# A change to a kernel

A Trainium2 kernel in raw Bass. Each change is traced through the code before it is run; then its result is given, and at the end why.

## The inputs

From the reference program:

~~~python
D_MODEL = 1024
BATCH = 1
SEQ = 256
DEPTH = 2
CHUNK = 64
N_MIXERS = 2
N_LAYERS_A = (DEPTH + 1) // 2
N_LAYERS_B = DEPTH // 2
SGU_BLOCK = 128
SGU_WIDTH = 2 * D_MODEL
SGU_GROUPS = 16
SGU_GROUP_DIM = SGU_WIDTH // SGU_GROUPS
RWKV_HEAD_DIM = 64
RWKV_HEADS = D_MODEL // RWKV_HEAD_DIM
DECAY_LORA = 64
AAA_LORA = 64
MV_LORA = 32
GATE_LORA = 128
FFN_HIDDEN = 4 * D_MODEL
RMS_EPS = 1e-6
LN_EPS = 1e-5
GN_EPS = 64e-5
DEPTH_2 = 1
ATTN_HEADS = 8
HEAD_DIM = 64
ATTN_WIDTH = ATTN_HEADS * HEAD_DIM
Q_BLOCK = 128
POOL_WINDOWS = (2, 4, 8, 16)
POOL_GROUPS = len(POOL_WINDOWS)
POOL_WIDTH = D_MODEL - ATTN_WIDTH
POOL_GROUP_DIM = POOL_WIDTH // POOL_GROUPS
IN_WIDTH = 3 * ATTN_WIDTH + ATTN_HEADS + POOL_WIDTH
N_EXPERT_GROUPS = 4
EXPERTS_PER_GROUP = 8
TOP_K_EXPERT = 2
D_EXPERT = 256
N_MOD = 6
EPS = 1e-6
NEG_INF = -1e30
FGATE_BIAS_INIT = 3.0
_drawn_inputs = setup_inputs
def setup_inputs(seed=0):
    out = dict(first_inputs(seed))
    for name, value in second_inputs(seed + 1).items():
        if name != "x":
            out[name + "_2"] = value
    return out
def setup_inputs(seed=0):
    import zlib
    import numpy as np
    out = dict(_drawn_inputs(seed))
    spreads = {}
    factors = {'sgu_b_in': 4.034,
     'sgu_ln_g': 3.485,
     'sgu_ln_b': 6.029,
     'rwkv_w_lora_a': 8.0,
     'rwkv_w_lora_b': 8.0,
     'rwkv_a0': 3.892,
     'rwkv_k_k': 4.035,
     'rwkv_k_a': 3.482,
     'rwkv_ln_g': 4.721,
     'rwkv_ln_b': 7.67,
     'norm_mix_g_2': 8.0,
     'norm_ffn_g_2': 4.723,
     'norm_final_g_2': 8.534,
     'b_fgate_2': 37.508,
     'pool_scale_2': 2.828,
     'b_router_group_2': 8.0,
     'b_router_expert_2': 8.0}
    for name, (base, spread) in spreads.items():
        noise = np.random.default_rng([zlib.crc32(name.encode()), seed]).standard_normal(out[name].shape)
        drawn = base * np.exp(spread * noise) if base else spread * noise
        out[name] = __import__('jax').numpy.asarray(drawn.astype(out[name].dtype))
    for name, factor in factors.items():
        out[name] = (out[name] * factor).astype(out[name].dtype)
    return out
~~~

## The kernel

This version passes the check below. Parts that the changes do not touch are left out, as marked.

~~~python
from contextlib import ExitStack
import numpy as np
import concourse.bass as bass
from concourse import mybir
F32 = mybir.dt.float32
F32R = mybir.dt.float32r
ALU = mybir.AluOpType
ACT = mybir.ActivationFunctionType
AX = mybir.AxisListType
P = 128
SEQ, D = 256, 1024
TT = SEQ // P
KT = D // P
# ... lines 14 to 16 left out
HEADS, HD = 16, 64
CH = 64
NCH = SEQ // CH
AH = 8
AW = AH * HD
PG = 4
# ... lines 23 to 35 left out
AHEAD = 3
SLOT = 2048
STAGES = [("sgu_v", 8), ("sgu_u", 8), ("sgu_out", 8), ("ffn0", 32), ("rwkv_k", 4), ("rwkv_r", 4),
          ("rwkv_v", 4), ("rwkv_o", 4), ("ffn1", 32), ("in2", 8), ("out2", 4)]
FIRST, PIECES = {}, 0
for _name, _count in STAGES:
    FIRST[_name] = PIECES
# ... lines 43 to 53 left out
CST, NCST = {}, 0
for _name, _count in CONSTS:
    CST[_name] = NCST
# ... lines 57 to 77 left out
    half = np.arange(P)[:, None] // HD
# ... lines 79 to 84 left out
def pool_matrices():
    out = np.zeros((PG, SEQ, SEQ), np.float32)
# ... lines 87 to 91 left out
    return np.ascontiguousarray(out.reshape(PG, TT, P, SEQ).transpose(2, 1, 0, 3))
def attention_constants():
    t, s = np.arange(P)[:, None], np.arange(P)[None, :]
    diag = np.where(s <= t, 0.0, NEG)
# ... lines 96 to 108 stand in the diff
          "rwkv_g_lora_a", "rwkv_g_lora_b", "final_norm_g", "norm_final_g_2",
          "b_ada_2"]
def build(nc, a, out):
    with ExitStack() as ctx:
        sems = {}
        def sem(name):
            if name not in sems:
                sems[name] = ctx.enter_context(nc.semaphore(name))
            return sems[name]
# ... lines 118 to 127 left out
        X = sb("X", TT * D)
        arena_at = where[0]
        arena = sb("arena", 11 * SLOT + SLOT // 2)
        cst = sb("cst", NCST)
# ... lines 132 to 136 left out
        zeros, zero_cols = zeros_bf[:, :], zeros_bf[:, 0:1].to_broadcast([P, 512])
        assert where[0] <= nc.sbuf_usable_end, where[0]
        Xv = X[:, :].rearrange("p (t d) -> p t d", t=TT)
        def slot(i, n=1):
            return arena[:, i * SLOT:(i + n) * SLOT]
        def slot_r(name, i, cols, skip=0):
            return sb(name, cols, F32R, at=arena_at + 4 * (i * SLOT + skip))
        def tiles(ap, k=KT):
            return ap.rearrange("p (k t) -> p k t", k=k)
# ... lines 146 to 148 left out
        def colv(name, j):
            return col[:, COL[name] + j:COL[name] + j + 1]
        ident = cc("ident")
# ... lines 152 to 161 left out
        gst = small[:, 128:224]
# ... lines 163 to 166 left out
        HhT, HlT = tiles(Hh[:, :]), tiles(Hl[:, :])
# ... lines 168 to 196 left out
        MASKED = {"Arb": (r_Arb, "incl_upper", 8), "Aak": (r_Aak, "strict_upper", 16), "Ark": (r_Ark, "incl_upper", 16)}
        MATRIX_STEPS = [("M", 0, 0), ("B", 0, 2), ("M", 1, 6), ("B", 1, 0), ("K", 0, 4), ("K", 1, 0)]
# ... lines 199 to 202 left out
        NR = NG + EXPERTS
        W_SMALL = KT * AH + KT * NR + PG * P
        B_SMALL = AH + NR
        s_w = slot(1)[:, 0:W_SMALL]
        s_b = slot(1)[:, W_SMALL:W_SMALL + B_SMALL]
# ... lines 208 to 210 left out
        w_pool = s_w[:, KT * (AH + NR):].rearrange("p (g n) -> p g n", g=PG)
        causal = s_c[:, 0:3 * P]
        cum = s_c[:, 3 * P:3 * P + TT * SEQ].rearrange("p (t n) -> p t n", t=TT)
        f_cols = s_c[:, 3 * P + TT * SEQ:]
# ... lines 215 to 219 left out
        finrow_first, finrow = arena[:, 11 * SLOT:11 * SLOT + D], slot(10)[:, 0:D]
        scaled_x = tiles(slot(9), TT)
        rstd_first = scr[:, 80:82]
        ss_first, std_first, eps_first = scr[:, 82:84], scr[:, 84:86], scr[:, 86:88]
# ... lines 224 to 239 stand in the diff
        iota = small[:, 384:640]
        slots12 = scr[:, 0:4].rearrange("p (w t) -> p w t", w=2)
        wslot = scr[:, 128:132].rearrange("p (b n) -> p b n", b=2)
        G12 = slot(8)[:, 0:4 * QUAD].rearrange("p (w t n) -> p w t n", w=2, t=TT)
        Gw = [slot(8)[:, (4 + 2 * b) * QUAD:(6 + 2 * b) * QUAD] for b in range(2)]
        token_weight = [arena[:, 11 * SLOT + 204 + 2 * w:11 * SLOT + 206 + 2 * w] for w in range(2)]
        Grs = [slot_r(f"Gr{b}", 9, TT * QUAD, TT * QUAD * b) for b in range(2)]
        GrT = [tiles(g[:, :], TT) for g in Grs]
        scatter = [slot_r(f"scatter{b}", 9, TT * QUAD, TT * QUAD * (b + 2)) for b in range(2)]
        picked = [tiles(slot(4 + b)) for b in range(2)]
# ... lines 250 to 264 left out
        C2h, C2l = slot_r("C2h", 8, SLOT), slot_r("C2l", 9, SLOT)
        C2hT, C2lT = tiles(C2h[:, :]), tiles(C2l[:, :])
        ro = arena[:, 11 * SLOT:11 * SLOT + D]
        ps = ctx.enter_context(nc.psum_tensor("ps", [P, 8, 512], F32))
# ... lines 269 to 277 left out
        hi_done, lo_done, used = sem("hi_done"), sem("lo_done"), sem("pieces_done")
# ... lines 279 to 300 left out
        def _(sp):
            def load(n, src, i=None, k=KT, per=0):
                if i is not None:
                    sp.wait_ge(lo_done, i * per + (n - RING + 1))
                elif n >= RING:
                    sp.wait_ge(*low_of(n - RING))
                sp.dma_start(piece(raw, n, k), src).then_inc(raw_in[n % RING], 16)
            sp.dma_start(Xv[:, 0, :], a["x"][0][0:P, :]).then_inc(sem("x_in0"), 16)
            sp.dma_start(ident, a["consts"][:, CST["ident"]:CST["ident"] + P]).then_inc(sem("ident_in"), 16)
# ... lines 310 to 364 left out
                ada_loads(1, i)
            w = krows(a["w_in_2"][0])
            for c in range(8):
# ... lines 368 to 378 stand in the diff
            def pair_loads(v, b, gate_up_free, down_free):
                sp.wait_ge(sem("gate_up_mm"), gate_up_free)
                for j in range(2):
                    for s_ in range(2):
                        expert_part(j, b + s_, v[s_])
                sp.wait_ge(sem("down_mm"), down_free)
                for s_ in range(2):
                    expert_part(2, b + s_, v[s_])
            for b in range(4):
                for j in range(3):
# ... lines 389 to 391 left out
                    else:
                        sp.wait_ge(used, PIECES - RING + n % RING + 1)
# ... lines 394 to 411 left out
        def _(pool):
            def lo(n, i=None):
                pool.wait_ge(hi_done, n + 1 if i is None else i * RING + (n + 1))
                pool.tensor_tensor(wlo[n % RING][:, :], raw[n % RING][:, :],
                                   whi[n % RING][:, :].bitcast(F32), ALU.subtract).then_inc(lo_done, 1)
# ... lines 417 to 422 left out
            pool.wait_ge(used, FIRST["rwkv_o"])
            for ap, odd in ((r_X, 1), (r_Y, 0)):
                pool.tensor_copy(ap.rearrange("p t h (s two) -> p (t h) s two", two=2)[:, :, :, odd],
                                 cc("ident64").rearrange("p (s two) -> p s two", two=2)[:, :, odd].unsqueeze(1
                                 ).to_broadcast([P, TT * HEADS, CH // 2])).then_inc(sem("Q_zero"), 1)
            for lv in range(1, 5):
                pool.memset(r_Q[lv].rearrange("p t h s -> p (t h s)"), 0.0).then_inc(sem("Q_zero"), 1)
            for name in ("Arb", "Aak", "Ark"):
                dst, mask, copied = MASKED[name]
# ... lines 432 to 445 left out
        def _(act):
            def hi(n, i=0, per=0):
                if isinstance(i, int):
                    n += per * i
                    if n >= PIECES:
                        return
                    act.wait_ge(raw_in[n % RING], 16 * (n // RING + 1))
                    if n >= RING:
                        act.wait_ge(used, n - RING + 1)
                else:
                    act.wait_ge(raw_in[n % RING], i * (16 * per // RING) + 16 * (n // RING + 1))
                    act.wait_ge(used, i * per + (n - RING + 1))
                act.activation(whi[n % RING][:, :], raw[n % RING][:, :], ACT.Copy).then_inc(hi_done, 1)
# ... lines 459 to 462 left out
                        act.wait_ge(sem("zeros"), 1)
# ... lines 464 to 480 left out
            act.wait_ge(sem("zeros"), 1)
# ... lines 482 to 553 left out
            def rwkv():
# ... lines 555 to 617 left out
                for q in range(4):
                    act.activation(r_ktm[:, q // 2, by_heads(q), :], turned(4 + q).rearrange("p (h s) -> p h s", h=8),
                                   ACT.Copy).then_inc(sem("turned"), 1)
                for q in range(4):
                    act.activation(r_AU[:, q // 2, by_heads(q), 0, :], turned(8 + q).rearrange("p (h s) -> p h s", h=8),
                                   ACT.Copy).then_inc(sem("turned"), 1)
# ... lines 624 to 626 left out
                for q in range(4):
                    src = turned(16 + q).rearrange("p (f n) -> p f n", f=2)
# ... lines 629 to 631 left out
                for q in range(4):
                    act.activation(r_AU[:, q // 2, by_heads(q), 1, :], turned(20 + q).rearrange("p (h s) -> p h s", h=8),
                                   ACT.Copy).then_inc(sem("turned"), 1)
# ... lines 635 to 642 left out
                for b in range(4):
# ... lines 644 to 646 left out
                    act.activation(gst[:, 32 + 8 * b:40 + 8 * b], gst[:, 64 + 8 * b:72 + 8 * b], ACT.Sqrt, bias=gn_eps,
                                   scale=1.0 / HD).then_inc(sem("gn_std"), 1)
# ... lines 649 to 655 left out
            def gates_and_mixer():
# ... lines 657 to 661 left out
                for t in range(TT):
                    act.wait_ge(x_part, 4 * 3 + 2 * t + 2)
                    act.activation(tiles(slot(4), 2)[:, t, :], Xv[:, t, :], ACT.Square, scale=D ** -0.5,
                                   accum_out=ss_first[:, t:t + 1]).then_inc(sem("norm_ss"), 1)
# ... lines 666 to 668 left out
                for t in range(TT):
                    act.wait_ge(sem("scaled_x"), t + 1)
                    act.activation(tiles(slot(4), 2)[:, t, :], scaled_x[:, t, :], ACT.Square, scale=D ** -0.5,
                                   accum_out=ss[:, t:t + 1]).then_inc(sem("norm_ss"), 1)
                    act.wait_ge(sem("norm_ss"), TT * nth(4) + t - 1)
                    act.wait_ge(sem("eps_first"), t + 1)
                    act.activation(std[:, t:t + 1], ss[:, t:t + 1], ACT.Sqrt, bias=eps_first[:, t:t + 1]
                                   ).then_inc(sem("norm_std"), 1)
                act.wait_ge(sem("modcol"), 2)
# ... lines 678 to 709 stand in the diff
                gains(5, r_h, lambda j: gain2[:, 8 + j:9 + j], lambda j: modcol[:, 24 + j:25 + j])
                act.wait_ge(sem("norm_xn"), TT * 6)
                for t in range(TT):
                    act.activation(tiles(XhT[:, t, :]), by_rows(t), ACT.Copy, scale=rstd[:, t:t + 1]
                                   ).then_inc(sem("x_hi"), 1)
                act.dma_start(finrow, a["norm_final_g_2"].unsqueeze(0).to_broadcast([P, D])
                              ).then_inc(sem("fin_in"), 16)
                act.wait_ge(sem("ro_logits"), 1)
                act.activation(ro[:, 72:80], ro[:, 72:80], ACT.Exp).then_inc(sem("ro_exp"), 1)
                act.wait_ge(sem("ro_logits"), 2)
                act.activation(ro[:, 200:202], ro[:, 200:202], ACT.Exp).then_inc(sem("ro_exp"), 1)
# ... lines 721 to 729 left out
                def two_quads(i):
                    for q in range(2):
                        for pr in range(2):
# ... lines 733 to 740 left out
                            for half in range(2):
                                ins = act.activation(Yh[:, 512 * half:512 * (half + 1)], ps[:, 4 + half, :], ACT.Copy,
                                                     scale=wslot[:, q, pr:pr + 1])
# ... lines 744 to 759 left out
        def _(dve):
            chained = [0]
            chain = sem("dve_chain")
            def do(ins):
                chained[0] += 1
                ins.then_inc(chain, 1)
            def settle():
                dve.wait_ge(chain, chained[0])
# ... lines 768 to 789 left out
            dve.memset(zeros, 0.0).then_inc(sem("zeros"), 1)
# ... lines 791 to 933 left out
            def rwkv():
# ... lines 935 to 1021 left out
                            do(dve.tensor_tensor(r_M[:, t, g::2, :], src[g], wide(cc("strict_lower")), ALU.mult))
# ... lines 1023 to 1116 left out
                for b in range(4):
                    group = slice(8 * b, 8 * (b + 1))
                    dve.wait_ge(sem("y_sq"), b + 1)
                    dve.tensor_reduce(var[:, group], eight(r_sq, b), AX.X, ALU.add).then_inc(sem("gn_var"), 1)
# ... lines 1121 to 1125 left out
                def gated(q):
# ... lines 1127 to 1132 left out
                    dve.tensor_tensor(src, src, r_gT[:, 2 * q:2 * q + 2, :], ALU.mult).then_inc(sem("y_gated"), 1)
                def low(q):
                    dve.wait_ge(sem("y_hi"), q + 1)
                    dve.tensor_tensor(ClT[:, 2 * q:2 * q + 2, :], ps[:, 4 + q, :].rearrange("p (f n) -> p f n", f=2),
                                      ChT[:, 2 * q:2 * q + 2, :].bitcast(F32), ALU.subtract).then_inc(sem("rwkv_T"), 1)
# ... lines 1138 to 1160 left out
            def gated_add(m, done, before, last):
                tmp = tiles(slot(7 if m else 4), 4)
                for b in range(4):
                    if m == 0 and b < 3:
                        dve.wait_ge(acc_done, before + b + 1)
                    else:
                        dve.wait_ge(done, last if m == 0 else b + 1)
# ... lines 1168 to 1171 left out
            def mixer2():
# ... lines 1173 to 1180 left out
                do(dve.reciprocal(rstd_first, std_first))
                modulation(1)
                scales(4)
                for j in range(KT):
# ... lines 1185 to 1187 left out
                    settle()
                    dve.tensor_tensor(HlT[:, j, :], r_h[:, j, :], HhT[:, j, :].bitcast(F32), ALU.subtract
                                      ).then_inc(sem("norm_h"), 1)
# ... lines 1191 to 1272 stand in the diff
                scales(5)
                logits = ro[:, 0:72].rearrange("p (t n) -> p t n", t=TT)
                lg, le = logits[:, :, 0:NG], logits[:, :, NG:].rearrange("p t (g e) -> p t g e", g=NG)
# ... lines 1276 to 1300 left out
                dve.tensor_tensor(gexp, lg, spread(gmax, NG), ALU.subtract).then_inc(sem("ro_logits"), 1)
# ... lines 1302 to 1312 left out
                dve.tensor_tensor(e2, m2, m1, ALU.subtract).then_inc(sem("ro_logits"), 1)
# ... lines 1314 to 1451 left out
            def transposed_split(name, dh, dl):
                for q in range(4):
                    dve.wait_ge(sem(f"{name}_tp"), q + 1)
                    both = slice(2 * q, 2 * q + 2)
                    src = ps[:, 4 + q, :].rearrange("p (f t) -> p f t", f=2)
                    do(dve.tensor_copy(dh[:, both, :], src))
                    settle()
                    dve.tensor_tensor(dl[:, both, :], src, dh[:, both, :].bitcast(F32),
                                      ALU.subtract).then_inc(sem(f"{name}_T"), 1)
# ... lines 1461 to 1466 left out
        def _(pe):
# ... lines 1468 to 1471 left out
            def have(n, i=None, per=0):
                if i is None:
                    pe.wait_ge(*low_of(n))
                else:
                    pe.wait_ge(lo_done, i * per + (n + 1))
                return n
            def feature_tiles(n, bank, xh, xl, wait_k=None):
                wh, wl = piece(whi, n, KT), piece(wlo, n, KT)
                for f in range(2):
                    for k in range(KT):
                        if wait_k and f == 0:
                            wait_k(k)
                        c = slice(P * f, P * (f + 1))
# ... lines 1485 to 1493 stand in the diff
                        c = slice(P * t, P * (t + 1))
# ... lines 1495 to 1503 stand in the diff
                            w = slice(512 * half, 512 * (half + 1))
                            ins = mm3(ps[:, 2 * t + half, :], xh[:, k, c], xl[:, k, c], wh[:, k, w], wl[:, k, w],
                                      first and k == 0, last and k == 1)
                        if 2 * t + half == 3:
                            ins.then_inc(used, 1)
                        elif mark:
                            ins.then_inc(acc_done, 1)
# ... lines 1511 to 1523 left out
            pe.wait_ge(sem("zeros"), 1)
            h_ready = norm(0)
            for c in range(8):
# ... lines 1527 to 1529 left out
                token_tiles(n, 2 * (c // 2 % 2), HhT, HlT, c % 2, h_ready if c < 2 else None).then_inc(used, 1)
            for c in range(8):
# ... lines 1532 to 1534 left out
                feature_tiles(n, 4 + c % 4, HhT, HlT).then_inc(used, 1)
# ... lines 1536 to 1887 left out
            def mixer2():
# ... lines 1889 to 1897 left out
                h_ready = norm(4)
                def f_gate():
                    pe.wait_ge(sem("small_in"), 48)
                    pe.wait_ge(sem("gates_done"), 1)
                    for t in range(TT):
                        for k in range(KT):
# ... lines 1904 to 1982 stand in the diff
                for t in range(TT):
                    for k in range(KT):
# ... lines 1985 to 1989 left out
                for t in range(TT):
                    for s_ in range(TT):
# ... lines 1992 to 2013 left out
                def scatter_add(buf, pair, finish=False):
                    for t in range(TT):
                        w = scatter[buf][:, SEQ * pair + P * t:SEQ * pair + P * (t + 1)]
                        for half in range(2):
                            h = slice(512 * half, 512 * (half + 1))
                            pe.matmul(ps[:, 2 * t + half, :], w, Yh[:, h], start=False, stop=False,
                                      skip_group_check=True)
                            pe.matmul(ps[:, 2 * t + half, :], w, Yl[:, h], start=False, stop=False,
                                      skip_group_check=True)
                            if finish:
                                pe.matmul(ps[:, 2 * t + half, :], zeros, zero_cols, start=False, stop=True,
                                          skip_group_check=True).then_inc(sem("moe_done"), 1)
# ... lines 2026 to 2092 left out
    def columns(v):
        return np.asarray(v, np.float32).reshape(-1, P).T
# ... lines 2095 to 2130 left out
~~~

## The check

Each version is built for the chip and then run in the instruction-level simulator with its race detector on. The run must end, and the outputs must be finite and agree with the reference within bounds. A version can fail by a data race, a semaphore race, a deadlock, NaN or inf, wrong values, a read of memory that it has not written, or a refusal by the build. The simulator fills memory that was never written with NaN and refuses most reads of bytes that still belong to an earlier tile.

## Change 1, to the kernel above

~~~diff
--- before.py
+++ after.py
@@ -96,13 +96,17 @@
     mask = np.concatenate([diag, np.zeros((P, P)), diag], 1)
     cum = (np.arange(SEQ)[:, None] <= np.arange(SEQ)[None, :]) * 1.0
     cum = cum.reshape(TT, P, SEQ).transpose(1, 0, 2).reshape(P, TT * SEQ)
-    rows = np.zeros((P, 2 + AH))
-    rows[AH:2 * AH, 0] = 1.0
-    rows[0:AH, 1] = 1.0
-    for h in range(AH):
-        rows[h, 2 + h] = rows[AH + h, 2 + h] = 1.0
+    rows = np.zeros((P, 2 + AH // 2))
+    for odd in range(2):
+        base = HD * odd
+        rows[base + AH:base + 2 * AH, 0] = 1.0
+        rows[base:base + AH, 1] = 1.0
+        for j in range(AH // 2):
+            h = 2 * j + odd
+            rows[base + h, 2 + j] = rows[base + AH + h, 2 + j] = 1.0
     return np.concatenate([mask, cum, rows], 1).astype(np.float32)
-ATTC = 3 * P + TT * SEQ + 2 + AH
+ATTC = 3 * P + TT * SEQ + 2 + AH // 2
+FR = HD + 2 * AH
 DIRECT = ["x", "ffn_w1", "ffn_w2", "sgu_w_in", "sgu_b_in", "sgu_b_s", "sgu_w_out", "rwkv_w_rkv",
           "rwkv_w_o", "w_ada_2", "w_in_2", "w_out_2", "w_expert_gate_2", "w_expert_up_2",
           "w_expert_down_2", "rwkv_w_lora_a", "rwkv_w_lora_b", "rwkv_a_lora_a", "rwkv_a_lora_b",
@@ -224,16 +228,23 @@
         qT, kT = tiles(slot(5)[:, 0:1024], 4), tiles(slot(5)[:, 1024:2048], 4)
         vtm, utm = tiles(slot(6)[:, 0:1024], TT), tiles(slot(6)[:, 1024:2048], TT)
         poolm = slot(7).rearrange("p (t g n) -> p t g n", t=TT, g=PG)
-        lf2 = arena[:, 11 * SLOT:11 * SLOT + 64].rearrange("p (t n) -> p t n", t=TT)
-        f_tmp = arena[:, 11 * SLOT + 64:11 * SLOT + 128]
-        f_a = arena[0:2 * AH, 11 * SLOT + 128:11 * SLOT + 384]
-        f_b = arena[0:2 * AH, 11 * SLOT + 384:11 * SLOT + 640]
-        f_bh = tiles(slot(4), AH)[0:2 * AH]
-        prob = slot(2)[:, 0:6 * P].rearrange("p (b n) -> p b n", b=2)
-        probT = slot(3)[:, 0:6 * P].rearrange("p (b n) -> p b n", b=2)
-        pdiff = slot(2)[:, 1024:1536].rearrange("p (b n) -> p b n", b=2)
-        pmix = slot(3)[:, 1024:1536].rearrange("p (b n) -> p b n", b=2)
-        att_stat = gst[:, 0:8].rearrange("p (b n) -> p b n", b=2)
+        f_at = 11 * SLOT
+        lf2 = arena[:, f_at:f_at + TT * 2 * FR].rearrange("p (t n) -> p t n", t=TT)
+        f_tmp = arena[:, f_at + 320:f_at + 336]
+        f_a = arena[0:FR, f_at + 384:f_at + 640]
+        f_b = arena[0:FR, f_at + 640:f_at + 896]
+        f_bh = tiles(slot(4)[:, 0:4 * SEQ], 4)[0:FR]
+        prob_at = CST["strict_lower"]
+        def prob(h):
+            if h // 2 % 2 == 0:
+                return slot(8)[:, 384 * (h % 2):384 * (h % 2 + 1)]
+            return cst[:, prob_at + 384 * (h % 2):prob_at + 384 * (h % 2 + 1)]
+        def probT(h):
+            place, n = (slot(0), h) if h < 5 else (slot(9), h - 5) if h < 7 else (slot(4)[:, 1024:SLOT], 0)
+            return place[:, 384 * n:384 * (n + 1)]
+        pdiff = slot(4)[:, 1408:1920].rearrange("p (b n) -> p b n", b=2)
+        att_max, att_sum = gst[:, 0:2 * AH], gst[:, 2 * AH:4 * AH].rearrange("p (t h) -> p t h", t=TT)
+        att_out = tiles(slot(5)[:, 0:1024], TT)
         moe_index = nc.alloc_sbuf_tensor_at("moe_index", [P, EXTRA + 1], mybir.dt.int32, offset=where[0])
         where[0] += 64
         assert where[0] <= nc.sbuf_usable_end, where[0]
@@ -368,11 +379,12 @@
                 if c < 4:
                     load(FIRST["in2"] + c, w[:, :, 256 * c:256 * (c + 1)])
                 else:
-                    at = 512 * (c // 2) + (AH if c >= 6 else 0)
+                    at = 3 * 512 + AH if c < 6 else 2 * 512
                     load(FIRST["in2"] + c, w[:, 4 * (c % 2):4 * (c % 2) + 4, at:at + 512], k=4)
             w = krows(a["w_out_2"][0])
             for c in range(4):
-                load(FIRST["out2"] + c, w[:, 2 * c:2 * c + 2, :], k=2)
+                k = (2 * c + KT // 2) % KT
+                load(FIRST["out2"] + c, w[:, k:k + 2, :], k=2)
             def expert_part(j, b, v):
                 sp.dma_start(w_e[b][j][:, :].rearrange("p (o n) -> p o n", o=1), w_expert[j][:, bass.ds(v, 1), :]
                              ).then_inc(sem(f"w_in{b // 2}{j}"), 16)
@@ -678,32 +690,54 @@
                 gains(4, HhT, lambda j: gain2[:, j:j + 1], lambda j: modcol[:, j:j + 1])
                 act.wait_ge(sem("gate_mm"), 9)
                 act.dma_start(slot(7), a["pool_matrices"]).then_inc(sem("pool_in"), 16)
-                for c in range(8):
-                    act.wait_ge(used, FIRST["in2"] + c + 1)
-                    if c < 4:
-                        act.activation((qT if c < 2 else kT)[:, 2 * (c % 2):2 * (c % 2) + 2, :],
-                                       ps[:, 4 + c, :].rearrange("p (f n) -> p f n", f=2), ACT.Copy,
-                                       scale=HD ** -0.5 if c < 2 else 1.0).then_inc(sem("in2_copied"), 1)
-                    elif c % 2:
-                        for t in range(TT):
-                            act.activation((vtm if c < 6 else utm)[:, t, :], ps[:, c - 1 + t, :], ACT.Copy
-                                           ).then_inc(sem("in2_copied"), 1)
-                    hi(FIRST["in2"] + c + AHEAD)
-                    if c == 3:
-                        fl = f_tmp[:, 16:32].rearrange("p (t n) -> p t n", t=TT)
+                IN, OUT = FIRST["in2"], FIRST["out2"]
+                fl = f_tmp.rearrange("p (t n) -> p t n", t=TT)
+                for c in range(4):
+                    act.wait_ge(used, IN + c + 1)
+                    act.activation((qT if c < 2 else kT)[:, 2 * (c % 2):2 * (c % 2) + 2, :],
+                                   ps[:, 4 + c, :].rearrange("p (f n) -> p f n", f=2), ACT.Copy,
+                                   scale=HD ** -0.5 if c < 2 else 1.0).then_inc(sem("in2_copied"), 1)
+                    hi(IN + c + AHEAD)
+                    if c == 0:
                         act.wait_ge(sem("f_negabs"), 1)
                         act.activation(fl, fl, ACT.Exp).then_inc(sem("f_ln"), 1)
                         act.wait_ge(sem("f_ln"), 1)
                         act.activation(fl, fl, ACT.Ln, bias=1.0).then_inc(sem("f_ln"), 1)
-                for h in range(AH):
-                    st = att_stat[:, h % 2, :]
-                    act.wait_ge(sem("att_max"), h + 1)
-                    p_ = prob[:, h % 2, :]
-                    act.activation(p_[:, 0:P], p_[:, 0:P], ACT.Exp, bias=st[:, 0:1], accum_out=st[:, 2:3])
-                    act.activation(p_[:, P:3 * P], p_[:, P:3 * P], ACT.Exp, bias=st[:, 1:2],
-                                   accum_out=st[:, 3:4]).then_inc(sem("att_exp"), 1)
-                for c in range(4):
-                    hi(FIRST["out2"] + c + AHEAD)
+                def exponentials(p):
+                    for h in (2 * p, 2 * p + 1):
+                        act.wait_ge(sem("att_max"), h + 1)
+                        for t, at in ((0, slice(0, P)), (1, slice(P, 3 * P))):
+                            ins = act.activation(prob(h)[:, at], ps[:, 2 * (p % 2) + h % 2, at], ACT.Exp,
+                                                 bias=att_max[:, 2 * h + t:2 * h + t + 1],
+                                                 accum_out=att_sum[:, t, h:h + 1])
+                        ins.then_inc(sem("att_exp"), 1)
+                def token_copies(dst, first):
+                    for t in range(TT):
+                        act.activation(dst[:, t, :], ps[:, first + t, :], ACT.Copy).then_inc(sem("in2_copied"), 1)
+                def pool_high(g):
+                    act.wait_ge(sem("pmix_mm"), g + 1)
+                    act.activation(C2hT[:, 4 + g, :], ps[:, 6 + g % 2, SEQ:2 * SEQ], ACT.Copy, scale=colv("pool_scale", g)
+                                   ).then_inc(sem("c2_hi"), 1)
+                exponentials(0)
+                hi(IN + 7)
+                exponentials(1)
+                act.wait_ge(used, IN + 6)
+                token_copies(utm, 6)
+                exponentials(2)
+                hi(OUT)
+                exponentials(3)
+                hi(OUT + 1)
+                pool_high(0)
+                pool_high(1)
+                act.wait_ge(used, IN + 8)
+                token_copies(vtm, 4)
+                pool_high(2)
+                pool_high(3)
+                hi(OUT + 2)
+                hi(OUT + 3)
+                for j in range(2):
+                    act.wait_ge(sem("att_tp"), j + 1)
+                    act.activation(C2h[:, 512 * j:512 * (j + 1)], ps[:, 6 + j, :], ACT.Copy).then_inc(sem("c2_hi"), 1)
             def moe():
                 act.dma_start(iota, a["iota"]).then_inc(sem("iota_in"), 16)
                 squares(5, 5)
@@ -1191,82 +1225,93 @@
                 gate_rows()
                 for t in range(TT):
                     do(dve.tensor_scalar(Xv[:, t, :], scaled_x[:, t, :], rstd_first[:, t:t + 1], None, ALU.mult))
-                z = f_tmp[:, 0:16].rearrange("p (t n) -> p t n", t=TT)
-                e = f_tmp[:, 16:32].rearrange("p (t n) -> p t n", t=TT)
+                z = ps[:, 3, 0:16].rearrange("p (t n) -> p t n", t=TT)
+                e = f_tmp.rearrange("p (t n) -> p t n", t=TT)
                 dve.wait_ge(sem("small_in"), 48)
+                do(dve.memset(lf2, 0.0))
                 dve.wait_ge(sem("f_mm"), 1)
-                do(dve.memset(lf2, 0.0))
-                do(dve.tensor_tensor(z, ps[:, 3, 0:16].rearrange("p (t n) -> p t n", t=TT),
-                                     s_b[:, 0:AH].unsqueeze(1).to_broadcast([P, TT, AH]), ALU.add))
+                do(dve.tensor_tensor(z, z, s_b[:, 0:AH].unsqueeze(1).to_broadcast([P, TT, AH]), ALU.add))
                 settle()
                 do(dve.tensor_scalar(e, z, -1.0, None, ALU.mult))
                 settle()
-                dve.tensor_tensor(e, e, z, ALU.min).then_inc(sem("f_negabs"), 1)
+                dve.tensor_tensor(e, z, e, ALU.min).then_inc(sem("f_negabs"), 1)
+                dve.wait_ge(sem("f_negabs"), 1)
                 do(dve.tensor_scalar(z, z, 0.0, None, ALU.min))
                 settle()
                 dve.wait_ge(sem("f_ln"), 2)
-                do(dve.tensor_tensor(lf2[:, :, 0:AH], z, e, ALU.subtract))
-                dve.tensor_tensor(lf2[:, :, 24:32], e, z, ALU.subtract).then_inc(sem("f_log"), 1)
+                for odd in range(2):
+                    at = HD * odd
+                    do(dve.tensor_tensor(lf2[:, :, at:at + AH], z, e, ALU.subtract))
+                    at = FR + HD * odd + AH
+                    ins = dve.scalar_tensor_tensor(lf2[:, :, at:at + AH], z, -1.0, e, ALU.mult, ALU.add)
+                    if odd == 0:
+                        do(ins)
+                settle()
+                ins.then_inc(sem("f_log"), 1)
                 dve.wait_ge(sem("F_mm"), 1)
-                do(dve.tensor_scalar(f_a, ps[0:16, 3, 0:SEQ], f_cols[0:16, 0:1], None, ALU.add))
-                do(dve.tensor_scalar(f_b, ps[0:16, 2, 0:SEQ], f_cols[0:16, 1:2], None, ALU.add))
-                settle()
-                for h in range(AH):
-                    ins = dve.tensor_scalar(f_bh[:, h, :], f_b, f_cols[0:16, 2 + h:3 + h], None, ALU.mult)
+                do(dve.tensor_scalar(f_a, ps[0:FR, 3, 0:SEQ], f_cols[0:FR, 0:1], None, ALU.add))
+                do(dve.tensor_scalar(f_b, ps[0:FR, 2, 0:SEQ], f_cols[0:FR, 1:2], None, ALU.add))
+                settle()
+                for j in range(AH // 2):
+                    ins = dve.tensor_scalar(f_bh[:, j, :], f_b, f_cols[0:FR, 2 + j:3 + j], None, ALU.mult)
                 ins.then_inc(sem("f_log"), 1)
-                for g in range(PG):
+                def maxima(p):
+                    for h in (2 * p, 2 * p + 1):
+                        score = ps[:, 2 * (p % 2) + h % 2, 0:3 * P]
+                        dve.wait_ge(sem("score_mm"), p + 1)
+                        do(dve.tensor_tensor(score, score, causal, ALU.add))
+                        settle()
+                        do(dve.tensor_reduce(att_max[:, 2 * h:2 * h + 1], score[:, 0:P], AX.X, ALU.max, negate=True))
+                        settle()
+                        dve.tensor_reduce(att_max[:, 2 * h + 1:2 * h + 2], score[:, P:3 * P], AX.X, ALU.max, negate=True
+                                          ).then_inc(sem("att_max"), 1)
+                def transposed(p):
+                    dve.wait_ge(sem("probT_mm"), p + 1)
+                    for h in (2 * p, 2 * p + 1):
+                        ins = dve.tensor_copy(probT(h), ps[:, 2 * (p % 2) + h % 2, 0:3 * P])
+                        if h % 2 == 0:
+                            do(ins)
+                    ins.then_inc(sem("probT"), 1)
+                def difference(g):
                     dve.wait_ge(sem("pool_mm"), g + 1)
                     if g >= 2:
                         dve.wait_ge(sem("pmix_mm"), g - 1)
-                    dve.tensor_copy(pdiff[:, g % 2, :], ps[:, 4 + g % 2, 0:SEQ]).then_inc(sem("pdiff"), 1)
-                    dve.wait_ge(sem("pmix_mm"), g + 1)
-                    do(dve.tensor_scalar(pmix[:, g % 2, :], ps[:, 6 + g % 2, 0:SEQ], colv("pool_scale", g), None,
-                                         ALU.mult))
-                    settle()
-                    do(dve.tensor_copy(C2hT[:, 4 + g, :], pmix[:, g % 2, :]))
-                    settle()
-                    dve.tensor_tensor(C2lT[:, 4 + g, :], pmix[:, g % 2, :], C2hT[:, 4 + g, :].bitcast(F32),
-                                      ALU.subtract).then_inc(sem("pool_done"), 1)
-                def softmax_in(h):
-                    p_, st = prob[:, h % 2, :], att_stat[:, h % 2, :]
-                    dve.wait_ge(sem("score_mm"), h + 1)
-                    if h >= 2:
-                        dve.wait_ge(sem("probT_mm"), h - 1)
-                    do(dve.tensor_tensor(p_, ps[:, h % 2, 0:3 * P], causal, ALU.add))
-                    settle()
-                    do(dve.tensor_tensor(p_, ps[:, 2 + h % 2, 0:3 * P], p_, ALU.add))
-                    settle()
-                    do(dve.tensor_reduce(st[:, 0:1], p_[:, 0:P], AX.X, ALU.max, negate=True))
-                    dve.tensor_reduce(st[:, 1:2], p_[:, P:3 * P], AX.X, ALU.max, negate=True
-                                      ).then_inc(sem("att_max"), 1)
-                def softmax_scale(h):
-                    p_, st = prob[:, h % 2, :], att_stat[:, h % 2, :]
-                    dve.wait_ge(sem("att_exp"), h + 1)
-                    do(dve.reciprocal(st[:, 2:4], st[:, 2:4]))
-                    settle()
-                    do(dve.tensor_scalar(p_[:, 0:P], p_[:, 0:P], st[:, 2:3], None, ALU.mult))
-                    dve.tensor_scalar(p_[:, P:3 * P], p_[:, P:3 * P], st[:, 3:4], None, ALU.mult
-                                      ).then_inc(sem("prob"), 1)
-                def softmax_out(h):
-                    dve.wait_ge(sem("probT_mm"), h + 1)
-                    if h >= 2:
-                        dve.wait_ge(sem("av_mm"), h - 1)
-                    dve.tensor_copy(probT[:, h % 2, :], ps[:, 4 + h % 2, 0:3 * P]).then_inc(sem("probT"), 1)
-                    if h % 2:
-                        dve.wait_ge(sem("av_mm"), h + 1)
-                        j = h // 2
-                        src = ps[:, 6 + j % 2, 0:SEQ]
-                        do(dve.tensor_copy(C2hT[:, j, :], src))
-                        settle()
-                        dve.tensor_tensor(C2lT[:, j, :], src, C2hT[:, j, :].bitcast(F32),
-                                          ALU.subtract).then_inc(sem("att_done"), 1)
-                dve.wait_ge(sem("pool_done"), PG)
-                softmax_in(0)
-                for h in range(AH):
-                    softmax_scale(h)
-                    if h + 1 < AH:
-                        softmax_in(h + 1)
-                    softmax_out(h)
+                    dve.tensor_copy(pdiff[:, g % 2, :], ps[:, 6 + g % 2, 0:SEQ]).then_inc(sem("pdiff"), 1)
+                def pool_low(g):
+                    dve.wait_ge(sem("c2_hi"), g + 1)
+                    dve.scalar_tensor_tensor(C2lT[:, 4 + g, :], ps[:, 6 + g % 2, SEQ:2 * SEQ], colv("pool_scale", g),
+                                             C2hT[:, 4 + g, :].bitcast(F32), ALU.mult, ALU.subtract
+                                             ).then_inc(sem("c2_lo"), 1)
+                settle()
+                maxima(0)
+                maxima(1)
+                transposed(0)
+                maxima(2)
+                transposed(1)
+                maxima(3)
+                transposed(2)
+                difference(0)
+                difference(1)
+                transposed(3)
+                pool_low(0)
+                pool_low(1)
+                difference(2)
+                difference(3)
+                pool_low(2)
+                pool_low(3)
+                dve.wait_ge(sem("att_exp"), AH)
+                do(dve.reciprocal(att_sum, att_sum))
+                settle()
+                for t in range(TT):
+                    dve.wait_ge(sem("av_mm"), t + 1)
+                    dve.tensor_tensor(att_out[:, t, :].rearrange("p (h s) -> p h s", h=AH),
+                                      ps[:, 4 + t, :].rearrange("p (h s) -> p h s", h=AH),
+                                      att_sum[:, t, :].unsqueeze(2).to_broadcast([P, AH, HD]), ALU.mult
+                                      ).then_inc(sem("att_scaled"), 1)
+                for j in range(2):
+                    dve.wait_ge(sem("c2_hi"), 4 + j + 1)
+                    dve.tensor_tensor(C2l[:, 512 * j:512 * (j + 1)], ps[:, 6 + j, :], C2h[:, 512 * j:512 * (j + 1)].bitcast(F32),
+                                      ALU.subtract).then_inc(sem("c2_lo"), 1)
                 settle()
                 gated_add(0, used, ACC_BEFORE["out2"], PIECES)
             def moe():
@@ -1485,9 +1530,9 @@
                         ins = mm3(ps[:, bank, 256 * f:256 * (f + 1)], wh[:, k, c], wl[:, k, c],
                                   xh[:, k, :], xl[:, k, :], k == 0, k == KT - 1)
                 return ins
-            def token_tiles(n, bank, xh, xl, half, wait_k=None):
+            def token_tiles(n, bank, xh, xl, half, wait_k=None, ts=range(TT)):
                 wh, wl = piece(whi, n, 4), piece(wlo, n, 4)
-                for t in range(TT):
+                for t in ts:
                     for k in range(4):
                         if wait_k and t == 0:
                             wait_k(4 * half + k)
@@ -1495,9 +1540,9 @@
                         ins = mm3(ps[:, bank + t, :], xh[:, 4 * half + k, c], xl[:, 4 * half + k, c],
                                   wh[:, k, :], wl[:, k, :], half == 0 and k == 0, half == 1 and k == 3)
                 return ins
-            def accumulate(n, xh, xl, first, last, mark=False):
+            def accumulate(n, xh, xl, first, last, mark=False, ts=range(TT)):
                 wh, wl = piece(whi, n, 2), piece(wlo, n, 2)
-                for t in range(TT):
+                for t in ts:
                     for half in range(2):
                         for k in range(2):
                             c = slice(P * t, P * (t + 1))
@@ -1904,79 +1949,122 @@
                             ins = pe.matmul(ps[:, 3, AH * t:AH * (t + 1)], r_h[:, k, P * t:P * (t + 1)], w_f[:, k, :],
                                             start=k == 0, stop=k == KT - 1)
                     ins.then_inc(sem("f_mm"), 1)
-                for c in range(8):
-                    n = have(FIRST["in2"] + c)
-                    if c < 4:
-                        feature_tiles(n, 4 + c, HhT, HlT, h_ready if c == 0 else None).then_inc(used, 1)
-                    else:
-                        pe.wait_ge(sem("in2_copied"), 2 * (c // 2) - 2)
-                        token_tiles(n, 4 + 2 * (c // 2 % 2), HhT, HlT, c % 2).then_inc(used, 1)
-                    if c == 0:
-                        f_gate()
-                    if c == 5:
-                        pe.wait_ge(sem("f_log"), 1)
-                        for b, at in ((3, 0), (2, 16)):
-                            for t in range(TT):
-                                ins = pe.matmul(ps[0:16, b, 0:SEQ], lf2[:, t, at:at + 16], cum[:, t, :],
-                                                start=t == 0, stop=t == TT - 1)
-                        ins.then_inc(sem("F_mm"), 1)
-                pe.wait_ge(sem("in2_copied"), 8)
-                pe.wait_ge(sem("pool_in"), 16)
+                def scores(p):
+                    if p >= 2:
+                        pe.wait_ge(sem("probT"), p - 1)
+                    pe.wait_ge(sem("in2_copied"), 3 if p < 2 else 4)
+                    blocks = ((slice(0, P), 0, P), (slice(P, 3 * P), 1, SEQ))
+                    for o, t, s_ in blocks:
+                        tok = slice(P * t, P * (t + 1))
+                        for odd in range(2):
+                            f = slice(HD * odd, HD * (odd + 1))
+                            pe.matmul(ps[:, 2 * (p % 2) + odd, o], qT[f, p, tok], kT[f, p, 0:s_], start=o.start == 0,
+                                      stop=False, skip_group_check=True)
+                    for o, t, s_ in blocks:
+                        tok = slice(P * t, P * (t + 1))
+                        for odd in range(2):
+                            f = slice(HD * odd, HD * odd + 2 * AH)
+                            ins = pe.matmul(ps[:, 2 * (p % 2) + odd, o], f_a[f, tok], f_bh[f, p, 0:s_], start=False,
+                                            stop=True, skip_group_check=True)
+                    ins.then_inc(sem("score_mm"), 1)
+                def prob_transposes(p):
+                    pe.wait_ge(sem("att_exp"), 2 * p + 2)
+                    for h in (2 * p, 2 * p + 1):
+                        for b in range(3):
+                            ins = pe.transpose(ps[:, 2 * (p % 2) + h % 2, P * b:P * (b + 1)], prob(h)[:, P * b:P * (b + 1)],
+                                               ident)
+                    ins.then_inc(sem("probT_mm"), 1)
                 def pool_mean(g):
+                    if g >= 2:
+                        pe.wait_ge(sem("c2_lo"), g - 1)
                     for t in range(TT):
-                        ins = pe.matmul(ps[:, 4 + g % 2, 0:SEQ], utm[:, t, P * g:P * (g + 1)], poolm[:, t, g, :],
+                        ins = pe.matmul(ps[:, 6 + g % 2, 0:SEQ], utm[:, t, P * g:P * (g + 1)], poolm[:, t, g, :],
                                         start=t == 0, stop=t == TT - 1)
                     ins.then_inc(sem("pool_mm"), 1)
                 def pool_mix(g):
                     pe.wait_ge(sem("pdiff"), g + 1)
-                    pe.matmul(ps[:, 6 + g % 2, 0:SEQ], w_pool[:, g, :], pdiff[:, g % 2, :],
+                    pe.matmul(ps[:, 6 + g % 2, SEQ:2 * SEQ], w_pool[:, g, :], pdiff[:, g % 2, :],
                               start=True, stop=True).then_inc(sem("pmix_mm"), 1)
+                def weighted_values():
+                    pe.wait_ge(sem("in2_copied"), 8)
+                    pe.wait_ge(sem("probT"), 4)
+                    for t in range(TT):
+                        for h in range(AH):
+                            o = ps[:, 4 + t, HD * h:HD * (h + 1)]
+                            for b in range(t + 1):
+                                ins = pe.matmul(o, probT(h)[:, P * (t + b):P * (t + b + 1)], vtm[:, b, HD * h:HD * (h + 1)],
+                                                start=b == 0, stop=b == t)
+                        ins.then_inc(sem("av_mm"), 1)
+                def out_transposes():
+                    for t in range(TT):
+                        pe.wait_ge(sem("att_scaled"), t + 1)
+                        if t == 0:
+                            pe.wait_ge(sem("c2_lo"), 4)
+                        for j in range(4):
+                            ins = pe.transpose(ps[:, 6 + j // 2, SEQ * (j % 2) + P * t:SEQ * (j % 2) + P * (t + 1)],
+                                               att_out[:, t, P * j:P * (j + 1)], ident)
+                            if t == TT - 1 and j % 2:
+                                ins.then_inc(sem("att_tp"), 1)
+                for c in range(4):
+                    n = have(FIRST["in2"] + c)
+                    feature_tiles(n, 4 + c, HhT, HlT, h_ready if c == 0 else None).then_inc(used, 1)
+                    if c == 0:
+                        f_gate()
+                    if c == 2:
+                        pe.wait_ge(sem("f_log"), 1)
+                        for b, at in ((3, 0), (2, FR)):
+                            for t in range(TT):
+                                ins = pe.matmul(ps[0:FR, b, 0:SEQ], lf2[:, t, at:at + FR], cum[:, t, :],
+                                                start=t == 0, stop=t == TT - 1)
+                        ins.then_inc(sem("F_mm"), 1)
+                def columns(c, t):
+                    n = have(FIRST["in2"] + c)
+                    ins = token_tiles(n, 6 if c < 6 else 4, HhT, HlT, c % 2, None, (t,))
+                    if t == 1:
+                        ins.then_inc(used, 1)
+                pe.wait_ge(sem("f_log"), 2)
+                scores(0)
+                pe.wait_ge(sem("in2_copied"), 4)
+                columns(4, 0)
+                scores(1)
+                columns(4, 1)
+                prob_transposes(0)
+                columns(5, 0)
+                scores(2)
+                columns(5, 1)
+                prob_transposes(1)
+                columns(6, 0)
+                scores(3)
+                columns(6, 1)
+                prob_transposes(2)
+                pe.wait_ge(sem("in2_copied"), 6)
+                pe.wait_ge(sem("pool_in"), 16)
                 pool_mean(0)
                 pool_mean(1)
-                for g in range(PG):
-                    if g >= 2:
-                        pe.wait_ge(sem("pool_done"), g - 1)
-                    pool_mix(g)
-                    if g + 2 < PG:
-                        pool_mean(g + 2)
-                pe.wait_ge(sem("f_log"), 2)
-                def scores(h):
-                    f, j = slice(HD * (h % 2), HD * (h % 2 + 1)), h // 2
-                    if h >= 2:
-                        pe.wait_ge(sem("att_max"), h - 1)
-                    for o, t, s_ in ((slice(0, P), 0, P), (slice(P, 3 * P), 1, SEQ)):
-                        tok = slice(P * t, P * (t + 1))
-                        pe.matmul(ps[:, h % 2, o], qT[f, j, tok], kT[f, j, 0:s_], start=True, stop=True)
-                    for o, t, s_ in ((slice(0, P), 0, P), (slice(P, 3 * P), 1, SEQ)):
-                        tok = slice(P * t, P * (t + 1))
-                        ins = pe.matmul(ps[:, 2 + h % 2, o], f_a[:, tok], f_bh[:, h, 0:s_], start=True, stop=True)
-                    ins.then_inc(sem("score_mm"), 1)
-                pe.wait_ge(sem("pool_done"), PG)
-                scores(0)
-                scores(1)
-                for h in range(AH):
-                    pe.wait_ge(sem("prob"), h + 1)
-                    if h >= 2:
-                        pe.wait_ge(sem("probT"), h - 1)
-                    for b in range(3):
-                        ins = pe.transpose(ps[:, 4 + h % 2, P * b:P * (b + 1)], prob[:, h % 2, P * b:P * (b + 1)], ident)
-                    ins.then_inc(sem("probT_mm"), 1)
-                    if h + 2 < AH:
-                        scores(h + 2)
-                    pe.wait_ge(sem("probT"), h + 1)
-                    j, f = h // 2, slice(HD * (h % 2), HD * (h % 2 + 1))
-                    if j >= 2:
-                        pe.wait_ge(sem("att_done"), j - 1)
-                    V = [vtm[:, t, HD * h:HD * (h + 1)] for t in range(TT)]
-                    o, pT = ps[f, 6 + j % 2, 0:SEQ], probT[:, h % 2, :]
-                    pe.matmul(o[:, 0:P], V[0], pT[:, 0:P], start=True, stop=True)
-                    pe.matmul(o[:, P:SEQ], V[0], pT[:, P:2 * P], start=True, stop=False)
-                    pe.matmul(o[:, P:SEQ], V[1], pT[:, 2 * P:3 * P], start=False, stop=True).then_inc(sem("av_mm"), 1)
-                for c in range(4):
+                columns(7, 0)
+                prob_transposes(3)
+                pool_mix(0)
+                pool_mix(1)
+                columns(7, 1)
+                pool_mean(2)
+                pool_mean(3)
+                pe.wait_ge(sem("probT"), 4)
+                def project(c, ts=range(TT)):
                     n = have(FIRST["out2"] + c)
-                    if c < 2:
-                        pe.wait_ge(sem("att_done"), 4)
-                    accumulate(n, C2hT[:, 2 * c:2 * c + 2, :], C2lT[:, 2 * c:2 * c + 2, :], c == 0, c == 3, c == 3)
+                    k = (2 * c + KT // 2) % KT
+                    if c != 1 or 0 in ts:
+                        pe.wait_ge(sem("c2_lo"), (2, 4, 5, 6)[c])
+                    accumulate(n, C2hT[:, k:k + 2, :], C2lT[:, k:k + 2, :], c == 0, c == 3, c == 3, ts)
+                project(0, (0,))
+                pool_mix(2)
+                pool_mix(3)
+                project(0, (1,))
+                weighted_values()
+                project(1, (0,))
+                out_transposes()
+                project(1, (1,))
+                project(2)
+                project(3)
             def moe():
                 norm(5)
                 pe.wait_ge(sem("norm_hi"), 4 * 6)
~~~

### Trace

1. Hunks in order.
- Constants: `rows` becomes [128, 6], with bands at partitions 0–15 and 64–79; `ATTC` shrinks by 4; `FR` = 80.
- Views: `lf2` grows and `f_tmp`, `f_a`, `f_b` move within the arena tail; `f_bh` has 4 tiles; `prob` uses slot 8 or `cst`; `probT` uses slots 0, 9, 4; `pdiff` is in slot 4; `att_out` is in slot 5.
- SP: column order of in2 pieces 4–7 and row order of out2 pieces.
- ACT: Exp straight from PSUM, pool high parts, copies, `hi` calls; semaphores `c2_hi`, `att_tp`.
- DVE: gate in PSUM bank 3, `maxima`, `transposed`, `difference`, `pool_low`, final scaling; `c2_lo`, `att_scaled`.
- PE: `ts` arguments, interleaved schedule, banks 0–7.

2. Arena tail. `lf2` takes 2·160 = 320 columns, `f_tmp` 320–335, `f_a` 384–639, `f_b` 640–895. The tail has 1024, so they are disjoint and inside. `dve.memset(lf2, 0.0)` now precedes `wait_ge(sem("f_mm"), 1)`. Could it overwrite `finrow_first`? The preceding loop reads `scaled_x`, the row's product, to write `Xv`; that product must already exist. Its producer is left out.

3. Forget-gate arithmetic. `z` is `ps[:, 3, 0:16]`. Every tensor op has one PSUM input plus SBUF (`s_b`, `e`), which the Trainium skill's PSUM page allows, and writes are fp32. `e = min(z, -z)` is in SBUF; DVE waits `f_negabs` before `z = min(z, 0)`; ACT does Exp and Ln on `fl`, the same 16 columns as `e`. Then `z - e` goes to columns 0–7 and 64–71, and `-z + e` to 88–95 and 152–159.
The late `settle()` sits after the last `scalar_tensor_tensor`, but `then_inc(f_log)` attaches to that instruction itself, the last in a strict-FIFO queue. Nothing is counted twice, because of the two `scalar_tensor_tensor` only that of odd 0 goes through `do`.

4. Does the band arithmetic give F(t) − F(s)? F matmuls put `lf2[:, t, 0:80]` in bank 3 and `lf2[:, t, 80:160]` in bank 2. `f_a` holds F on base+0..7 and 1 on base+8..15; `f_b` holds 1 on base+0..7 and −F on base+8..15. For j = 3, odd = 1, h = 7: the mask keeps rows 71 and 79. Contracting 64:80 gives F7(t) − F7(s). Rows 16–63 are zero and unread. The algebra holds.

5. Score accumulation. For p = 0, odd = 0: the first matmul covers 0:128 with `start=True` and clears bank 0's bits; the second covers 128:384 with `start=False`, finds bits clear and overwrites; the two `f_a` matmuls add. All write 128 partitions, so the quadrants match. Among these score matmuls each bank sees only row start 0 (odd 0) or 64 (odd 1), so different row tiles of theirs do not meet in a bank.
`scores(0)` follows `f_log` 2, after DVE has read banks 3 and 2; `scores(1)` then takes banks 2 and 3. Operands: `in2_copied` 3 means q pieces 0, 1 and k piece 2, enough for p < 2; p ≥ 2 asks for 4.

6. Score banks under reuse. For h = 0: DVE masks bank 0, two maxima, `att_max`; ACT reads it, `att_exp`; PE transposes after `att_exp` 2p+2; DVE copies after `probT_mm`. `scores(2)` on banks 0, 1 waits `probT` 1, `scores(3)` waits `probT` 2. While ACT reads bank 0, DVE is in bank 1. Ownership is serial.
Reuse of `prob`: pair 2 overwrites slot 8 after `att_max` 5; `maxima(2)` stands after `transposed(0)`, which waits `probT_mm` 1. Pair 3 in `cst` is likewise behind `transposed(1)`.

7. SBUF overlaps. `prob` in slot 8 uses 0–767; the pool part of `C2h` uses 1024–2047; `C2h[:, 0:512]` is written only after `att_tp` 1, long after all prob transposes. `probT`: h 0–4 end at 1920 of slot 0; h 5, 6 use 0–767 of slot 9, overwritten by `C2l[:, 0:512]` only after `c2_hi` 5, behind `av_mm`; h 7 uses 1024–1407 of slot 4, `pdiff` 1408–1919, `f_bh` 0–1023. `att_out` replaces `qT` after `av_mm` 1, past `scores(3)`. The occupants of slot 0 and the contents of `cst` beyond `strict_lower` are defined in left-out lines; shown uses of `strict_lower` and the masks are in rwkv, earlier.

8. in2 pieces. c = 4, 5 read from 1544 (u), c = 6, 7 from 1024 (v). `columns(4..5)` fill banks 6, 7 and ACT copies them to `utm` at `used` IN+6; `columns(6..7)` fill banks 4, 5 and go to `vtm` at IN+8. PE waits `in2_copied` 4 before bank 6, by which point banks 4–7 are all copied. Half 1 accumulates, since `start` needs `half == 0`, and no other start hits banks 6, 7 between pieces 4 and 5, or banks 4, 5 between pieces 6 and 7: `pool_mean` in banks 6, 7 comes after `columns(5,1)` and the copies (`in2_copied` 6).

9. Pool path. g = 0: mean in bank 6 columns 0–255, `difference(0)`, mix in columns 256–511 after `pdiff` 1, `pool_high` (ACT), then `pool_low` after `c2_hi` 1. g = 2: `pool_mean` waits `c2_lo` 1, so both readers have left bank 6. `pdiff` reuse waits `pmix_mm` 1. `pool_low` has one PSUM and one SBUF tensor, and gives ps·scale − high. Last trip g = 3: `pool_high(3)` needs `pmix_mm` 4, `pool_low(3)` gives `c2_lo` 4.

10. Can the engines wait in a circle? ACT: `exponentials(0)` needs `scores(0)`; `hi(IN+7)` needs earlier pieces; then `exponentials(1)`, `used` IN+6. PE reaches `columns(5,1)` via `prob_transposes(0)` (`att_exp` 2) and `scores(2)` (`probT` 1), both available. `exponentials(3)` needs `scores(3)`, behind `transposed(1)`, behind `att_exp` 4. `pool_high(0)` needs `pool_mix(0)`, behind `prob_transposes(3)` (`att_exp` 8) and `difference(0)`. `used` IN+8 needs `pool_mix(1)`, independent of later ACT work. `project(0,(0,))` needs `hi(OUT)`, issued before `exponentials(3)`, and `c2_lo` 2. `pool_high(3)` precedes `hi(OUT+2)`, which is first needed only in `project(2)`. `RING` is left out; with 3 or more these waits still resolve. No cycle appears.

11. Values and output. Each (t, h) group in bank 4+t finishes before the next `start`, so clearing bits does no harm. Blocks t+b = 0, 1, 2 match the transposed layout. PE waited `in2_copied` 8 before banks 4, 5. DVE scales by the reciprocal of `att_sum[:, t, h]`. `out_transposes` waits `c2_lo` 4 before banks 6, 7; tile j lands at 256·(j%2)+128t, so `C2h[:, 512j:…]` is tiles 2j, 2j+1. `att_tp` 1 frees bank 6 while PE finishes bank 7.

12. Projection. k = 4, 6, 0, 2 in both the load and `project`; waits 2, 4, 5, 6 on `c2_lo` match the producers. Start is on c = 0 in each of banks 0–3, after `probT` 4. `used` rises once per piece, at bank 3; c = 3 gives three `acc_done`, as `gated_add` expects. `gated_add` overwrites slot 4 after these.

13. Weighing. Every traced wait has a producer and every bank a single owner. The riskiest new access is `probT` 5–6 sharing slot 9 with `C2l`, closed by `dve.wait_ge(sem("c2_hi"), 4 + j + 1)`. What remains open is left-out occupancy of slot 0 and `cst`. The forecast is a pass.

Verdict before the run: it passes the check (chance of passing: 80 in 100).

### Result

The version passed the check. It also gave the right result on a Trainium2 chip.

## Why change 1 passed

A near version failed with a data race:

~~~text
PsumBankConflict: PSUM bank conflict (core 0): DVE READ(ps) and the earlier Activation READ(ps) both use PSUM bank 6, partitions 0-31, and nothing orders them: the earlier instruction is Activation instruction #424 and engine DVE is only synchronized with Activation instructions through #423.
Prior Instruction I-1496 : ACT Activation wait:S[att_tp]>=1 out=[dt.float32r@C2h_102_set+256:[[2048, 128], [1, 256]]] in=[dt.float32@ps_set+3328:[[4096, 128], [1, 256]], 0, 1, 0] func=ActivationFunctionType.Copy  update:S[c2_hi]++1
[cut]
~~~

From that version to this one:

~~~diff
--- before.py
+++ after.py
@@ -736,8 +736,7 @@
                 hi(OUT + 2)
                 hi(OUT + 3)
-                for j in range(4):
-                    act.wait_ge(sem("att_tp"), j // 2 + 1)
-                    act.activation(C2hT[:, j, :], ps[:, 6 + j // 2, SEQ * (j % 2):SEQ * (j % 2 + 1)], ACT.Copy
-                                   ).then_inc(sem("c2_hi"), 1)
+                for j in range(2):
+                    act.wait_ge(sem("att_tp"), j + 1)
+                    act.activation(C2h[:, 512 * j:512 * (j + 1)], ps[:, 6 + j, :], ACT.Copy).then_inc(sem("c2_hi"), 1)
             def moe():
                 act.dma_start(iota, a["iota"]).then_inc(sem("iota_in"), 16)
@@ -1310,8 +1309,8 @@
                                       att_sum[:, t, :].unsqueeze(2).to_broadcast([P, AH, HD]), ALU.mult
                                       ).then_inc(sem("att_scaled"), 1)
-                for j in range(4):
+                for j in range(2):
                     dve.wait_ge(sem("c2_hi"), 4 + j + 1)
-                    dve.tensor_tensor(C2lT[:, j, :], ps[:, 6 + j // 2, SEQ * (j % 2):SEQ * (j % 2 + 1)],
-                                      C2hT[:, j, :].bitcast(F32), ALU.subtract).then_inc(sem("c2_lo"), 1)
+                    dve.tensor_tensor(C2l[:, 512 * j:512 * (j + 1)], ps[:, 6 + j, :], C2h[:, 512 * j:512 * (j + 1)].bitcast(F32),
+                                      ALU.subtract).then_inc(sem("c2_lo"), 1)
                 settle()
                 gated_add(0, used, ACC_BEFORE["out2"], PIECES)
@@ -2055,5 +2054,5 @@
                     k = (2 * c + KT // 2) % KT
                     if c != 1 or 0 in ts:
-                        pe.wait_ge(sem("c2_lo"), (2, 4, 6, 8)[c])
+                        pe.wait_ge(sem("c2_lo"), (2, 4, 5, 6)[c])
                     accumulate(n, C2hT[:, k:k + 2, :], C2lT[:, k:k + 2, :], c == 0, c == 3, c == 3, ts)
                 project(0, (0,))
~~~

The tightest place is the split of the transposed attention output in banks 6 and 7, where Activation takes the high part and DVE the low part of the same bank. Now `for j in range(2)` copies all of `ps[:, 6 + j, :]` in one Activation instruction. DVE's `dve.wait_ge(sem("c2_hi"), 4 + j + 1)` therefore passes only when Activation has finished with that bank. At j = 0, `c2_hi` is 4 from the pool part plus 1.

The near version counted by half bank. Its first copy, j = 0, raised `c2_hi` to 5, and DVE could then read bank 6 while the copy for j = 1 still read columns 256–511. The message fits: #424 writes `C2h` at +256 from `ps_set+3328`, which is 6·512 + 256, and DVE is synchronized only through #423, the j = 0 copy. The DVE read is likely the j = 0 subtract; the message does not print it.

The deciding rule is in the message and the Trainium skill's PSUM page: two different engines on one bank and quadrant collide, reads against reads and disjoint columns included. The `c2_lo` waits moved from `(2, 4, 6, 8)` to `(2, 4, 5, 6)` because two producers went.

The trace in hindsight. The forecast was right. Step 11 comes nearest the deciding place: it has `C2h[:, 512j:…]` as tiles 2j and 2j+1 and `att_tp` 1 freeing bank 6 while PE finishes bank 7. It does not ask whether Activation and DVE can read one bank together. Step 13 quotes the very wait that protects the bank, but uses it for `probT` sharing slot 9 with `C2l`; the bank conflict is closed only by its general remark on single owners. Steps 2, 7 and 10 rested partly on left-out lines: the producer of `scaled_x`, the occupants of slot 0 and `cst`, and `RING`. The pass settles these for the simulator, and the chip's result was right as well.

To carry over. When ACT and DVE both read a PSUM bank and a semaphore passes it between them, check that the awaited count covers the last ACT access to the whole bank, even if both only read and the columns are disjoint.
